# A change to a kernel

A Trainium2 kernel in raw Bass. Each change is traced through the code before it is run; then its result is given, and at the end why.

## The inputs

From the reference program:

~~~python
D_MODEL = 2048
BATCH = 1
SEQ = 256
DEPTH = 1
DEC_BATCH = 8
DEC_SEQ = 1
PAST_LEN = 2048
PAGE_SIZE = 128
NSA_HEADS = 16
NSA_KV_HEADS = 2
NSA_GROUP = NSA_HEADS // NSA_KV_HEADS
NSA_DH = 64
CMP_BLOCK = 32
CMP_STRIDE = 16
CMP_SPAN = CMP_BLOCK // CMP_STRIDE
CMP_HIDDEN = 64
SEL_BLOCK = 64
SEL_TOPK = 16
SEL_FORCE = 1.0e6
NSA_WINDOW = 512
DIL_PAIRS = ((128, 1), (512, 4), (2048, 16))
DIL_GROUPS = len(DIL_PAIRS)
DIL_HPG = 4
DIL_HEADS = DIL_GROUPS * DIL_HPG
DIL_DH = 128
ROPE_THETA = 500000.0
ROPE_FRACTION = 4
RMS_EPS = 1e-6
D_FF = ((8 * D_MODEL + 3 * 256 - 1) // (3 * 256)) * 256
Q_BLOCK = 128
NEG_INF = -1e30
NSA_Q_W = NSA_HEADS * NSA_DH
NSA_KV_W = 3 * 2 * NSA_KV_HEADS * NSA_DH
NSA_GATE_W = 3 * NSA_HEADS
DIL_QKV_W = 3 * DIL_HEADS * DIL_DH
MERGE_W = 2 * D_MODEL
PROJ_W = NSA_Q_W + NSA_KV_W + NSA_GATE_W + DIL_QKV_W + MERGE_W
DIL_OUT_W = DIL_HPG * DIL_DH
kernel_name = 'adaln_nsa_dilated_parallel_decoder_step'
~~~

The reference program's inputs, by name, type and shape:

~~~text
x_prompt: float32 [1, 256, 2048]
x_sample: float32 [8, 1, 2048]
cache_cmp_kv: float32 [1, 160, 128, 2, 2, 64]
cache_sel_kv: float32 [1, 160, 128, 2, 2, 64]
cache_win_kv: float32 [1, 8, 512, 2, 2, 64]
cache_dil1_kv: float32 [1, 8, 128, 2, 4, 128]
cache_dil2_kv: float32 [1, 8, 512, 2, 4, 128]
cache_dil3_kv: float32 [1, 8, 2048, 2, 4, 128]
page_table: int32 [8, 16]
c_prompt: float32 [1, 2048]
c_sample: float32 [8, 2048]
w_ada: float32 [1, 2048, 12288]
b_ada: float32 [1, 12288]
norm1_g: float32 [1, 2048]
w_in: float32 [1, 2048, 10544]
cmp_w1: float32 [1, 2, 32, 64, 64]
cmp_w2: float32 [1, 2, 64, 64]
cmp_pe: float32 [1, 2, 32, 64]
w_br_nsa: float32 [1, 1024, 2048]
w_br_dil: float32 [1, 512, 2048]
w_out: float32 [1, 2048, 2048]
norm2_g: float32 [1, 2048]
w_gate: float32 [1, 2048, 5632]
w_up: float32 [1, 2048, 5632]
w_down: float32 [1, 5632, 2048]
normf_g: float32 [2048]
~~~

## The kernel

This version passes the check below. Parts that the changes do not touch are left out, as marked.

~~~python
from contextlib import ExitStack
import numpy as np
import concourse.bass as bass
import concourse.mybir as mybir
from concourse.alu_op_type import AluOpType as ALU
F32 = mybir.dt.float32
F32R = mybir.dt.float32r
I32 = mybir.dt.int32
U32 = mybir.dt.uint32
ACT = mybir.ActivationFunctionType
AX = mybir.AxisListType
P = 128
D = 2048
KT = D // P
RD = 32
TP, B = 256, 8
# ... lines 17 to 26 left out
WIN = 512
DIL = ((128, 1), (512, 4), (2048, 16))
NG, HG, DD = 3, 4, 128
DHEADS = NG * HG
# ... lines 31 to 35 left out
C_MERGE = C_DIL + 3 * DHEADS * DD
PROJ_W = C_MERGE + 2 * D
CW = 256
SLOT = KT * CW
# ... lines 40 to 107 left out
class Signal:
    def __init__(self, sem, seen):
        self.sem, self.seen, self.marks, self.n = sem, seen, {}, 0
    def mark(self, *key, by=1):
        self.n += by
        if key:
            assert key not in self.marks, key
            self.marks[key] = self.n
        return self.sem, by
    def at(self, *key):
        if self.seen is None:
            return self.sem, 1
        return self.sem, self.seen[key]
# ... lines 121 to 137 left out
def program(nc, i_, o_, ctx, seen):
    signals = {}
    def sem(name):
        return ctx.enter_context(nc.semaphore(name))
# ... lines 142 to 144 left out
    WORDS = 53192
    mem_at = -(-nc.sbuf_base // 32) * 32
    mem = ctx.enter_context(nc.sbuf_tensor("mem", [P, WORDS], F32))
# ... lines 148 to 153 left out
    def part(words, at=None):
        a = top[0] if at is None else at
        if at is None:
            top[0] += -(-words // 8) * 8
        assert a + words <= WORDS, (a + words, WORDS)
        return mem[:, a:a + words]
# ... lines 160 to 166 left out
    ident, ones = const("ident"), const("ones")
# ... lines 168 to 183 left out
    def slot(s, k=KT, n=CW):
        a = ring0 + s * SLOT if s < 3 else fourth
        return piece(a, SLOT, F32)[:, 0:k * n].rearrange("p (k n) -> p k n", n=n)
# ... lines 187 to 241 left out
    late = mem[:, at0 + 1540:at0 + 2352]
# ... lines 243 to 246 left out
    qn = mem[:, at0:at0 + 384].rearrange("p (j r) -> p j r", r=RD)
    Pn = mem[:, at0 + 384:at0 + 768].rearrange("p (g h r) -> p g h r", g=NG, h=HG)
    oR = wide[:, 0:B * P].rearrange("p (b f) -> p b f", f=P)
    win = mem[:, at0:at0 + 1024].rearrange("p (u t f) -> p u t f", u=2, t=4)
    oRd = mem[:, at0 + 768:at0 + 768 + P]
    prod = mem[:, region + KT * T:region + (KT + 4) * T].rearrange("p (j t) -> p j t", t=T)
    xs8 = rstd[:, 0:B].unsqueeze(1)
    mT = mem[:, region:region + KT * T].rearrange("p (j t) -> p j t", t=T)
    fT = mem[:, region:region + FT * T].rearrange("p (j t) -> p j t", t=T)
    fourth = region + FT * T
    assert fourth + SLOT <= WORDS
    spare = fourth + SLOT
    dead_consts = CONST["cos_nsa"][0]
    def tiles_at(*runs):
# ... lines 261 to 270 stand in the diff
    m_low = tiles_at((region, KT))
    KD = FT // 4
    down_high = [spare, spare + KD * P, dead_consts, dead_consts + KD * P]
    f_high = tiles_at((hT0, 16), (oN0, 12), (spare + 2 * KD * P, 16))
# ... lines 275 to 282 left out
    c_rows = mem[:, region:region + D]
    c_silu = mem[:, region + D:region + 2 * D]
    x_tm = mem[:, region + 2 * D:region + 4 * D].rearrange("p (q f) -> p q f", q=QT)
    x_ts = mem[:, region + 4 * D:region + 5 * D]
    vec_rows = mem[:, region + 5 * D:region + 5 * D + 2 * P].rearrange("p (u f) -> p u f", u=2)
    assert region + 5 * D + 512 <= fourth
    ada_row = tmp.rearrange("p j t -> p (j t)")[:, 0:1024].rearrange("p (u n) -> p u n", u=2)
    y_tm, y_ts = x_tm, x_ts
    pages = ctx.enter_context(nc.sbuf_tensor("pages", [P, B], I32))
    runs = ctx.enter_context(nc.sbuf_tensor("runs", [P, B], U32))
    bank = [ctx.enter_context(nc.psum_tensor(f"bank{n}", [P, 512], F32)) for n in range(8)]
    const_loaded = sem("const_loaded")
    rows_loaded = sem("rows_loaded")
    loaded = [signal(f"slot{s}_loaded") for s in range(4)]
    pe_, act_, dve_ = signal("pe_step"), signal("act_step"), signal("dve_step")
# ... lines 298 to 306 left out
    caches_copied = signal("caches_copied")
    ada_in = [signal(f"ada_weights{s}_in") for s in range(4)]
# ... lines 309 to 314 left out
    ff_high, ff_low, ff_half = sem("ffn_high_parts"), sem("ffn_low_parts"), sem("ffn_halves_used")
    nf_sq, nf_used = sem("last_norm_squares"), sem("last_norm_squares_used")
    dn_high, dn_low, dn_half = sem("down_high_parts"), sem("down_low_parts"), sem("down_halves_used")
    dn_t, dn_kept = sem("down_products"), sem("down_kept")
    w_ld = {ph: [sem(f"{ph}_loaded{s}") for s in range(4)] for ph in ("merge", "wout", "ffn", "down")}
    w_ada, w_in, w_out = i_["w_ada"][0], i_["w_in"][0], i_["w_out"][0]
# ... lines 321 to 326 left out
    TILES = [("gate", 0)] + [(("k", "v")[j % 2], j // 2) for j in range(6)] + [("q", j) for j in range(8)] \
        + [(k, h) for k in ("dq", "dk", "dv") for h in range(DHEADS)]
    NT = len(TILES)
# ... lines 330 to 342 left out
    LASTN = NT - 1
    UNITS = [("n", qt, h) for h in range(H) for qt in range(QT)] + [("d", qt, h) for h in range(HG) for qt in range(QT)]
    NU = len(UNITS)
    def blocks(u):
# ... lines 347 to 353 left out
        return [(g * W + kb * P, P, tmV[:, kb, g * HG + h, :]) for g in range(NG) for kb in range(qt + 1)]
    block = ctx.enter_context(nc.Block())
    @block.sync
    def _(sp):
        sp.dma_start(c_all, i_["const"][:, 0:CONST_P]).then_inc(const_loaded, 16)
        sp.dma_start(c_rows[0:1, :], i_["c_prompt"]).then_inc(rows_loaded, 16)
        sp.dma_start(c_rows[1:1 + B, :], i_["c_sample"]).then_inc(rows_loaded, 16)
        sp.dma_start(vec_rows[0:96, 0, :], i_["b_ada"][0].rearrange("(j f) -> j f", f=P)).then_inc(rows_loaded, 16)
        for n, v in enumerate((i_["norm1_g"][0], i_["norm2_g"][0], i_["normf_g"])):
# ... lines 363 to 384 stand in the diff
                w1 = i_["cmp_w1"][0].rearrange("s (m l) d e -> (l d) s m e", l=2)
                for s in range(2):
                    for j in range(2):
                        sp.dma_start(w1p[:, s, :, j, :], w1[:, s, 8 * j:8 * j + 8, :]).then_inc(rows_loaded, 16)
# ... lines 389 to 400 stand in the diff
        sp.dma_start(before_c, i_["const"][:, before_at:eye_at]).then_inc(sample_const, 16)
        for u in range(5 * B):
            s, b, kind = u % 3, u % B, u // B
            flat = slot(s).rearrange("p k n -> p (k n)")
            if kind in (1, 2):
# ... lines 406 to 410 left out
                sp.dma_start(win[:, w], i_["cache_win_kv"][0, b].rearrange("(p t) s h d -> p t s (h d)", t=4)[:, :, kv])\
                    .then_inc(*win_in[w].mark("use", u, by=16))
            elif kind >= 3:
                sp.wait_ge(*pe_.at("used", u - 3))
                kv = kind - 3
                for g, (w, d) in enumerate(DIL):
                    src = i_[f"cache_dil{g + 1}_kv"][0, b].rearrange("(n r) s h d -> n r s (h d)", r=d)[:, 0, kv]
                    sp.dma_start(flat[:, g * 512:(g + 1) * 512], src)\
                        .then_inc(*loaded[s].mark(*(("use", u) if g == 2 else ()), by=16))
# ... lines 420 to 422 left out
        def merge_load(s, col):
            if s < 2:
                sp.dma_start(slot(s), rows(w_in, bass.ds(col, CW))).then_inc(w_ld["merge"][s], 16)
            else:
                sp.dma_start(slot(2)[:, 0:8, :], rows(w_bn, slice(0, CW))).then_inc(w_ld["merge"][2], 16)
                sp.dma_start(slot(2)[:, 8:12, :], rows(w_bd, slice(0, CW))).then_inc(w_ld["merge"][2], 16)
        for s in range(3):
            sp.wait_ge(*pe_.at("used", 5 * B - 1 - (5 * B - 1 - s) % 3))
            merge_load(s, (C_MERGE, C_MERGE + D, 0)[s])
        with sp.Fori(1, 8) as i:
            cols = [sp.snap(i * CW + C_MERGE), sp.snap(i * CW + (C_MERGE + D))]
# ... lines 434 to 437 left out
        for i in range(2):
            for s in range(4):
# ... lines 440 to 444 left out
                sp.dma_start(slot(s), rows(w_out, slice((4 * i + s) * CW, (4 * i + s + 1) * CW))).then_inc(w_ld["wout"][s], 16)
        for s in range(4):
            sp.wait_ge(wo_half, 10 + 2 * s)
            sp.dma_start(slot(s), rows((w_gate, w_up)[s % 2], bass.ds((s // 2) * CW, CW))).then_inc(w_ld["ffn"][s], 16)
        with sp.Fori(1, 11) as i:
            cols = [sp.snap(i * (2 * CW)), sp.snap(i * (2 * CW) + CW)]
            for s in range(4):
                sp.wait_ge(ff_half, i * 8 + (2 * s - 6))
                sp.dma_start(slot(s), rows((w_gate, w_up)[s % 2], bass.ds(cols[s // 2], CW)))\
                    .then_inc(w_ld["ffn"][s], 16)
        def down_load(s, col):
            sp.dma_start(slot(s, KD), w_down[s * KD * P:(s + 1) * KD * P, col].rearrange("(k p) n -> p k n", p=P))\
                .then_inc(w_ld["down"][s], 16)
        for s in range(4):
            sp.wait_ge(ff_half, 80 + 2 * s + 2)
            down_load(s, bass.ds(0, CW))
        with sp.Fori(1, 8) as i:
            col = sp.snap(i * CW)
            for s in range(4):
                sp.wait_ge(dn_half, i * 8 + (2 * s - 6))
                down_load(s, bass.ds(col, CW))
        for k in range(0, KT, 4):
            sp.wait_ge(*act_.at("y", k + 2))
            sp.wait_ge(*dve_.at("y", k + 3))
            cols = slice(k * P, (k + 4) * P)
            sp.dma_start(o_["y_prompt"][0].rearrange("(q p) f -> p q f", p=P)[:, :, cols], y_tm[:, :, cols])\
                .then_inc(*outs_stored.mark(by=16))
        sp.dma_start(o_["y_sample"].rearrange("b o f -> (b o) f"), y_ts[0:B, :]).then_inc(*outs_stored.mark("y", by=16))
        sp.wait_ge(*outs_stored.at("y"))
        sp.wait_ge(*caches_copied.at("all"))
# ... lines 475 to 477 left out
    @block.gpsimd
    def _(pool):
        def gathers(uses):
# ... lines 481 to 515 stand in the diff
        mm, turn = nc.tensor.matmul, nc.tensor.transpose
        pe.wait_ge(const_loaded, 16)
        pe.wait_ge(rows_loaded, 8 * 16)
        pe.wait_ge(*dve_.at("silu"))
        for k in range(KT):
            last = turn(bank[0][:, 9 * k:9 * k + 9], c_silu[0:9, k * P:(k + 1) * P], ident[0:9, 0:9])
        last.then_inc(*pe_.mark("siluT"))
        turn(bank[1][:, 0:96], vec_rows[0:96, 0, :], ident[0:96, 0:96])
        turn(bank[1][:, 96:144], vec_rows[0:48, 1, :], ident[0:48, 0:48]).then_inc(*pe_.mark("vecT"))
        for k in range(KT):
# ... lines 526 to 528 left out
            for q in range(QT):
                turn(z[:, q * P:(q + 1) * P], x_tm[:, q, k * P:(k + 1) * P], ident)
            turn(z[:, TP:T], x_ts[0:B, k * P:(k + 1) * P], ident[0:B, 0:B]).then_inc(*pe_.mark("xT", k))
        pe.wait_ge(*dve_.at("siluP"))
        pe.wait_ge(*dve_.at("vecT"))
        pe.wait_ge(*dve_.at("xT", KT - 1))
# ... lines 535 to 561 stand in the diff
        for k in range(KT):
            stat("n1", k)
        pe.wait_ge(*act_.at("h", "n1"))
        pe.wait_ge(*dve_.at("h", "n1"))
        def rope(n):
# ... lines 567 to 572 left out
            mm(bank[4 + n % 2][:, 0:T], const("rot_nsa" if kind in "kq" else "rot_dil"), tmp[:, n % 3, :],
# ... lines 574 to 577 left out
        def token_major(n):
# ... lines 579 to 583 left out
            for q in range(QT):
                turn(bank[6 + n % 2][:, q * P:(q + 1) * P], source(n)[:, q * P:(q + 1) * P], ident)
            turn(bank[6 + n % 2][0:B, TP:TP + P], source(n)[:, TP:T], ident).then_inc(*pe_.mark("tm", n))
        for n in range(NT + 2):
            if n < NT:
# ... lines 589 to 601 left out
                last.then_inc(*pe_.mark("acc", n))
            if n == 1:
# ... lines 604 to 606 left out
                turn(bank[6][0:B, 128:176], tmp[0:48, 0, TP:T], ident[0:48, 0:48]).then_inc(*pe_.mark("gateT"))
# ... lines 608 to 614 left out
        def compress_turns(tag, pairs, kTc, nt):
            for sh in range(4):
                for half in range(max(1, nt // 4)):
                    i = sh * max(1, nt // 4) + half
                    for t in range(min(nt, 4)):
                        tt = half * 4 + t
                        src = pairs[:, tt, sh * P:(sh + 1) * P]
# ... lines 622 to 654 left out
        pe.wait_ge(*dve_.at("roped", NT - DHEADS - 1))
        compress_turns("p", pairsP, kTcP, 1)
        compress("p", kTcP, 1)
        def scores(u):
# ... lines 659 to 662 left out
            if kind == "n":
                kv, g = h // G, h % G
                r = slice(kv * DH, (kv + 1) * DH)
                q = qK[r, g, qt * P:(qt + 1) * P]
                for br in range(2):
                    mm(bank[0][:, br * W:(br + 1) * W], q, kT[r, br + 1, 0:W], start=True, stop=True)
                mm(bank[1][:, 0:NBP], q, kcP[r, 0:NBP], start=True, stop=True).then_inc(*pe_.mark("s", u))
            else:
                for g in range(NG):
                    z = bank[0][:, g * W:(g + 1) * W] if g < 2 else bank[1][:, 0:W]
                    last = mm(z, dqk[:, g * HG + h, qt * P:(qt + 1) * P], dqk[:, DHEADS + g * HG + h, 0:W], start=True, stop=True)
                last.then_inc(*pe_.mark("s", u))
        def probs(u):
# ... lines 676 to 678 left out
            for n, (c, k, _) in enumerate(blocks(u)):
                last = turn(bank[2 + n // 4][0:k, (n % 4) * P:(n % 4 + 1) * P], E[:, u % 2, c:c + k], ident)
            last.then_inc(*pe_.mark("pt", u))
        def pv(u):
# ... lines 683 to 689 left out
            for n, (c, k, v) in enumerate(bl):
                last = mm(out, v, PT[0:k, n * P:(n + 1) * P], start=(n == 0), stop=(n == len(bl) - 1))
            last.then_inc(*pe_.mark("pv", u))
        pe.wait_ge(*act_.at("kvc", "p"))
        pe.wait_ge(*dve_.at("kvc", "p"))
        pe.wait_ge(*act_.at("tm", LASTN))
# ... lines 696 to 705 stand in the diff
        NX = 4 * B
        for x in range(NX + 2):
            if x < NX:
                b, kv, eighth = x // 4, x % 4 // 2, x % 2
                if x % 4 == 0:
                    pe.wait_ge(*pages_in[b % 3].at("use", b))
                for half, e in enumerate((act_, dve_)):
                    if x >= 2:
                        pe.wait_ge(*e.at("cx", x - 2))
                    for t in range(4):
                        last = turn(bank[4 + 2 * (x % 2) + half][:, t * P:(t + 1) * P],
                                    slot(b % 3)[:, 8 * eighth + 4 * half + t, kv * P:(kv + 1) * P], ident)
# ... lines 718 to 720 left out
            if x >= 2 and x % 2 == 0:
# ... lines 722 to 724 left out
                for sh in (2 * kv, 2 * kv + 1):
                    for l in range(8):
                        last = mm(bank[b % 2][:, sh * P:(sh + 1) * P], w1p[:, kv, l, :, :].rearrange("p j e -> p (j e)"),
                                  KS[:, sh * 1024 + l * P:sh * 1024 + (l + 1) * P], start=(l == 0), stop=(l == 7))
                last.then_inc(*pe_.mark("hid" if kv else "hx", b))
            if x >= 5 and (x - 5) % 4 == 0 and (x - 5) // 4 < B:
# ... lines 731 to 733 left out
                for h in range(2):
                    mm(bank[2][h * 64:(h + 1) * 64, 0:NBS], w2[0:64, 0, :], gl[:, h, 0:NBS], start=True, stop=True)
                for h in range(2):
                    last = mm(bank[2][0:NBS, P + h * 64:P + (h + 1) * 64], gl[:, 2 + h, 0:NBS], w2[0:64, 1, :], start=True, stop=True)
                last.then_inc(*pe_.mark("kvc", b))
            if x >= 6 and (x - 6) % 4 == 0 and (x - 6) // 4 < B - 1:
                b = (x - 6) // 4
                pe.wait_ge(*act_.at("kvc", b))
                mm(bank[3][:, 0:NBS], qbd[:, b, :], kcS[:, 0:NBS], start=(b == 0), stop=(b == B - 1)).then_inc(*pe_.mark("cs", b))
        b = B - 1
        pe.wait_ge(*act_.at("kvc", b))
        mm(bank[3][:, 0:NBS], qbd[:, b, :], kcS[:, 0:NBS], start=False, stop=True).then_inc(*pe_.mark("cs", b))
        pe.wait_ge(*dve_.at("cp"))
        mm(bank[0][0:H, 0:NBS], const("group"), pcmp[:, 0:NBS], start=True, stop=True).then_inc(*pe_.mark("imp"))
        pe.wait_ge(*dve_.at("cpg"))
        turn(bank[1][0:NBS, 0:P], pcmp[:, 0:NBS], ident).then_inc(*pe_.mark("cpt"))
        pe.wait_ge(*dve_.at("sel"))
        mm(bank[0][:, 256:256 + NSEL], const("spread")[0:H, :], sel[0:H, 0, :], start=True, stop=True).then_inc(*pe_.mark("spread"))
# ... lines 752 to 797 left out
        for b in range(B):
# ... lines 799 to 809 left out
            mm(out, ptc[0:NBS, rows_b], vcS[0:NBS, b, :], start=False, stop=True).then_inc(*pe_.mark("pvS", b))
# ... lines 811 to 866 left out
        turn(bank[1][:, 0:RD], oRd[0:RD, :], ident[0:RD, 0:RD]).then_inc(*pe_.mark("oTd"))
# ... lines 868 to 919 left out
        def ffn(i, first):
            for s in range(4):
# ... lines 922 to 926 left out
                for f in range(2):
                    pe.wait_ge(ff_low, i * 8 + (2 * s + f + 1))
                    split_products(bank[2 * s + f][:, 0:T], slot_at(s), ffn_high[(2 * s + f) % 4], f, KT, h_high, h_low,
                                   True, True, "h_low" if first and s == f == 0 else None).then_inc(ff_half, 1)
# ... lines 931 to 933 left out
        def down(i, u, first, very_first=False):
            if not first:
                pe.wait_ge(dn_kept, i * 4 + (2 * u - 2))
            for s in range(4):
                for f in range(2):
                    pe.wait_ge(dn_low, i * 16 + (8 * u + 2 * s + f + 1))
                    split_products(bank[2 * u + f][:, 0:T], slot_at(s), down_high[(2 * s + f) % 4], f, KD,
                                   f_high[s * KD:(s + 1) * KD], f_low[s * KD:(s + 1) * KD], s == 0, s == 3,
                                   f"f_low{s}" if very_first and f == 0 else None).then_inc(dn_half, 1)
        def last_stat(i, u, start=False, stop=False):
            for f in range(2):
                pe.wait_ge(nf_sq, i * 4 + (2 * u + f + 1))
                mm(bank[7][:, 0:T], ones, tmp[:, 2 * u + f, :], start=(start and f == 0), stop=(stop and f == 1)).then_inc(nf_used, 1)
# ... lines 947 to 955 left out
        for k in range(KT):
# ... lines 957 to 960 left out
            for q in range(QT):
                turn(z[:, q * P:(q + 1) * P], hT[:, k, q * P:(q + 1) * P], ident)
            turn(z[0:B, TP:TP + P], hT[:, k, TP:T], ident).then_inc(*pe_.mark("y", k))
# ... lines 964 to 970 left out
    def _(act):
        A, cp = nc.scalar.activation, nc.scalar.copy
        act.wait_ge(rows_loaded, 8 * 16)
        A(c_silu[0:9, :], c_rows[0:9, :], ACT.Sigmoid).then_inc(*act_.mark("sig"))
# ... lines 975 to 985 stand in the diff
            if gate is None:
                return
            for k in range(KT):
                act.wait_ge(*dve_.at("hs", tag, k))
                A(hT[:, k, 0:TP], hT[:, k, 0:TP], ACT.Identity, bias=modT[:, gate * KT + k, 0:1])\
                    .then_inc(*act_.mark(*(("h", tag) if k == KT - 1 else ("h", tag, k))))
        def weights_high(n):
            act.wait_ge(*proj_in[n % 4].at("proj", n))
# ... lines 994 to 1000 stand in the diff
        act.wait_ge(*dve_.at("h", "n1"))
        for k in range(KT):
            act.wait_ge(*(act_.at("h", "n1", k) if k < KT - 1 else act_.at("h", "n1")))
            cp(half_tile(n1_high[k]), hT[:, k, :]).then_inc(*act_.mark("n1_high", k))
        tiles = dict(enumerate(TILES))
        stores = [0, 0]
        def tm(n):
# ... lines 1008 to 1013 left out
            if kind in "kv":
                dst, row = tmN[:, :, 2 * j + (kind == "v"), :], 2 * j + (kind == "v")
            elif kind == "dv":
                dst, row = tmV[:, :, j, :], 6 + DHEADS + j
            else:
# ... lines 1019 to 1021 left out
                dst, row = stage[:, u, :, (j % 2) * P:(j % 2 + 1) * P], 6 + j
            cp(dst, zq).then_inc(*act_.mark())
            cp(tmS[0:B, row, :], z[0:B, TP:TP + P]).then_inc(*act_.mark("tm", n))
            if kind == "dk" and j % 2:
                u, g, hh = (j // 2) % 2, j // HG, (j % HG) - 1
                act.wait_ge(*act_.last())
                o = o_[f"p_dil{g + 1}"][0, 0]
                if g == 0:
                    act.dma_start(o[:, 0, hh:hh + 2, :].rearrange("t h d -> t (h d)"), stage[:, u, 1, :])\
                        .then_inc(*stage_stored[u].mark(by=16))
                else:
                    act.dma_start(o[:, 0, hh:hh + 2, :].rearrange("(q p) h d -> p q (h d)", p=P), stage[:, u, :, :])\
                        .then_inc(*stage_stored[u].mark(*(("last",) if j >= DHEADS - 4 else ()), by=16))
            if kind == "v":
                act.wait_ge(*act_.last())
                name = ("cmp", "sel", "win")[j]
                act.dma_start(o_["p_" + name][0, 0].rearrange("(q p) s h d -> p q (s h d)", p=P),
                              tmN[:, :, 2 * j:2 * j + 2, :].rearrange("p q j f -> p q (j f)"))\
                    .then_inc(*(cmp_stored.mark("p_cmp", by=16) if j == 0 else rows_stored.mark(by=16)))
                dst = o_["s_" + name][0, :, 0] if j < 2 else o_["s_win"][0, :, WIN - 1]
                act.dma_start(dst.rearrange("b s h d -> b (s h d)"),
                              tmS[0:B, 2 * j:2 * j + 2, :].rearrange("p j f -> p (j f)")).then_inc(*rows_stored.mark(by=16))
            if kind == "dv" and j % HG == HG - 1:
# ... lines 1045 to 1047 left out
                if g == 0:
                    act.dma_start(o.rearrange("t h d -> t (h d)"), tmV[:, 1, 0:HG, :].rearrange("p j f -> p (j f)"))\
                        .then_inc(*rows_stored.mark(by=16))
                else:
                    act.dma_start(o.rearrange("(q p) h d -> p q (h d)", p=P),
                                  tmV[:, :, g * HG:(g + 1) * HG, :].rearrange("p q j f -> p q (j f)"))\
                        .then_inc(*rows_stored.mark(by=16))
                for kv in range(2):
                    r = 6 + kv * DHEADS + g * HG
                    act.dma_start(o_[f"s_dil{g + 1}"][0, :, DIL[g][0] - 1, kv].rearrange("b h d -> b (h d)"),
                                  tmS[0:B, r:r + HG, :].rearrange("p j f -> p (j f)"))\
                        .then_inc(*rows_stored.mark(*(("all",) if (g, kv) == (NG - 1, 1) else ()), by=16))
        for n in range(NT + 2):
            if n < NT:
                act.wait_ge(*pe_.at("acc", n))
# ... lines 1063 to 1073 left out
                cp(tmp[0:m, n % 3, :], bank[n % 4][0:m, 0:T]).then_inc(*act_.mark("raw", n))
# ... lines 1075 to 1085 left out
        def compress(tag, kTc, nt, kc):
            per = max(1, nt // 4)
            for i in range(0, 4 * per, 2):
# ... lines 1089 to 1091 left out
                cp(kTc[:, sh, half * 512:half * 512 + w], bank[4 + i % 2][:, 0:w]).then_inc(*act_.mark("ctr", tag, i))
# ... lines 1093 to 1100 left out
            cp(kc, bank[1][:, 0:nb]).then_inc(*act_.mark("kvc", tag))
# ... lines 1102 to 1104 left out
        cp(peb[0:64, :], bank[3][0:64, 0:2]).then_inc(*act_.mark("peb"))
        compress("p", kTcP, 1, kcP[:, 0:NBP])
        def pt_copy(u):
# ... lines 1108 to 1119 left out
            for n, (o, s) in enumerate(marks):
                cp(o, s).then_inc(*act_.mark(*(("pt", u) if n == len(marks) - 1 else ())))
        def o_copy(u):
# ... lines 1123 to 1125 left out
            if kind == "n":
                r = slice((h % 2) * DH, (h % 2 + 1) * DH)
                cp(oN[r, h // 2, qt * P:(qt + 1) * P], z[r, 0:P]).then_inc(*act_.mark("o", u))
            else:
                cp(oD[:, h, qt * P:(qt + 1) * P], z[:, 0:P]).then_inc(*act_.mark("o", u))
        for u in range(NU + 2):
            if u < NU:
                kind, qt, h = UNITS[u]
                W = P * (qt + 1)
                act.wait_ge(*dve_.at("nm", u))
                e = E[:, u % 2, :]
                if kind == "n":
# ... lines 1138 to 1143 left out
                    A(e[:, 0:3 * W], e[:, 0:3 * W], ACT.Exp, bias=small[:, 8 * (u % 2):8 * (u % 2) + 1], scale=SC_D,
                      accum_out=small[:, 16 + 8 * (u % 2):17 + 8 * (u % 2)]).then_inc(*act_.mark("e", u))
            if 1 <= u <= NU:
# ... lines 1147 to 1152 stand in the diff
            if x < NX:
                act.wait_ge(*pe_.at("cx", x, 0))
                for h, l in PARTS:
                    cp(pair_columns(x, 0, h, l), turned_tokens(x, 0, h, l)).then_inc(*act_.mark(*(("cx", x) if (h, l) == (1, 1) else ())))
            if x >= 4 and x % 4 == 0:
                b = x // 4 - 1
                act.wait_ge(*pe_.at("hid", b))
                cp(cbsh[0:64].rearrange("p (j n) -> p j n", j=4)[:, :, 0:NBS],
# ... lines 1161 to 1164 left out
            if x >= 5 and x % 4 == 1:
                b = x // 4 - 1
                act.wait_ge(*pe_.at("kvc", b))
                cp(kcS[:, 0:NBS], bank[2][:, 0:NBS]).then_inc(*act_.mark())
                cp(vcS[0:NBS, b, :], bank[2][0:NBS, P:2 * P]).then_inc(*act_.mark("kvc", b))
# ... lines 1170 to 1173 left out
        cp(ptc[0:NBS, :], bank[1][0:NBS, 0:P]).then_inc(*act_.mark("cpt"))
        for y in range(0, 5 * B, 2):
            act.wait_ge(*pe_.at("ky", y))
            cp(KS[:, (y % 8) * 512:(y % 8 + 1) * 512], bank[4 + y % 3][:, :]).then_inc(*act_.mark("ky", y))
        act.wait_ge(*dve_.at("sm"))
        for br, (a, z) in enumerate(((0, 2056), (2056, 2576))):
            A(SS[:, a:z], SS[:, a:z], ACT.Exp, bias=small[:, 10 + br:11 + br], scale=SC_N,
              accum_out=small[:, 12 + br:13 + br]).then_inc(*act_.mark(*(("se",) if br else ())))
        for i in (0, 2, 4):
            act.wait_ge(*pe_.at("spt", i))
            cp(PTn[:, 4 * i:4 * i + 4, :].rearrange("p j r -> p (j r)"), bank[5 + i % 3][:, :]).then_inc(*act_.mark("pt", "s", i))
        act.wait_ge(*pe_.at("pvS", B - 1))
        for n in range(2):
            cp(oR[0:H, 4 * n:4 * n + 4, :].rearrange("p b f -> p (b f)"), bank[n][0:H, :]).then_inc(*act_.mark())
# ... lines 1188 to 1194 left out
        for z in range(0, NG * B, 2):
            act.wait_ge(*pe_.at("kz", z))
            cp(KS[:, (z % 8) * 512:(z % 8 + 1) * 512], bank[5 + z % 3][:, :]).then_inc(*act_.mark("kz", z))
# ... lines 1198 to 1204 left out
        cp(oRd[0:RD, :], bank[0][0:RD, 0:P]).then_inc(*act_.mark("oRd"))
        act.wait_ge(*pe_.at("oTd"))
        cp(oD[:, :, TP:T], bank[1][:, 0:RD].rearrange("p (b h) -> p h b", b=B)).then_inc(*act_.mark("oD"))
        def high(a, buffer, f, k_tiles, done):
            raw = piece(a, SLOT, F32)[:, 0:k_tiles * CW].rearrange("p (k n) -> p k n", n=CW)[:, :, f * P:(f + 1) * P]
            cp(half_chunk(buffer, k_tiles), raw).then_inc(done, 1)
# ... lines 1211 to 1216 left out
        def merge(i, first):
            for s in range(3):
                act.wait_ge(w_ld["merge"][s], i * (32 if s == 2 else 16) + (32 if s == 2 else 16))
                for f in range(2):
# ... lines 1221 to 1224 left out
                    if first and n in (0, 2):
                        for k in range(KT) if n == 0 else range(KT, KT + 12):
                            cp(half_tile(x_high[k]), xs[k]).then_inc(*act_.mark("x_high", k))
                if s == 0 and not first:
                    act.wait_ge(mg_half, i * 6)
                    act.dma_start(slot(2)[:, 0:8, :], rows(w_bn, bass.ds(i * CW, CW))).then_inc(w_ld["merge"][2], 16)
                    act.dma_start(slot(2)[:, 8:12, :], rows(w_bd, bass.ds(i * CW, CW))).then_inc(w_ld["merge"][2], 16)
# ... lines 1232 to 1241 left out
        for n in range(16):
# ... lines 1243 to 1250 left out
            if n == 0:
                act.wait_ge(mg_half, 48)
                for k in range(KT):
                    act.wait_ge(mg_kept, k + 1)
                    cp(half_tile(x_high[k]), mT[:, k, :]).then_inc(*act_.mark("m_high", k))
# ... lines 1256 to 1262 left out
        for k in range(KT):
            act.wait_ge(*(act_.at("h", "n2", k) if k < KT - 1 else act_.at("h", "n2")))
            act.wait_ge(*dve_.at("h", "n2"))
            cp(half_tile(h_high[k]), hT[:, k, :]).then_inc(*act_.mark("h_high", k))
        def ffn(i, first):
            for s in range(4):
                act.wait_ge(w_ld["ffn"][s], i * 16 + 16)
                for f in range(2):
# ... lines 1271 to 1273 left out
                    if not first or n >= 4:
                        act.wait_ge(ff_half, i * 8 + (n - 3))
# ... lines 1276 to 1279 left out
                for f in range(2):
                    act.wait_ge(ff_half, i * 8 + (2 * g + f + 1))
# ... lines 1282 to 1287 left out
        def down(i, u, very_first=False):
            for s in range(4):
                act.wait_ge(w_ld["down"][s], i * 32 + (16 * u + 16))
                for f in range(2):
                    n = 2 * s + f
                    if not very_first or n >= 4:
                        act.wait_ge(dn_half, i * 16 + (8 * u + n - 3))
                    high(slot_at(s), down_high[n % 4], f, KD, dn_high)
                    if very_first and f == 0:
                        for k in range(KD):
                            cp(half_tile(f_high[s * KD + k]), fT[:, s * KD + k, :]).then_inc(*act_.mark(f"f_high{s}", k))
        act.wait_ge(ff_half, 88)
# ... lines 1300 to 1306 left out
        for k in range(0, KT, 2):
            act.wait_ge(*pe_.at("y", k))
            z = bank[k % 8]
            cp(y_tm[:, :, k * P:(k + 1) * P], z[:, 0:TP].rearrange("p (q f) -> p q f", q=QT)).then_inc(*act_.mark())
            cp(y_ts[0:B, k * P:(k + 1) * P], z[0:B, TP:TP + P]).then_inc(*act_.mark("y", k))
    @block.vector
    def _(dve):
# ... lines 1314 to 1317 left out
        v.memset(siluP, 0.0).then_inc(*dve_.mark("siluP_clear"))
# ... lines 1319 to 1325 left out
        v.tensor_copy(siluP[:, :, 0:9], bank[0][:, 0:KT * 9].rearrange("p (k c) -> p k c", c=9)).then_inc(*dve_.mark("siluP"))
        for k in range(1, KT, 2):
            dve.wait_ge(*pe_.at("xT", k))
# ... lines 1329 to 1342 stand in the diff
            if k >= 4:
                dve.wait_ge(*pe_.at("sq", tag, k - 4))
            v.tensor_tensor(tmp[:, k % 4, :], xT[:, k, :], xT[:, k, :], ALU.mult).then_inc(*dve_.mark("sq", tag, k))
        def norm(tag, g, shift):
# ... lines 1347 to 1353 left out
            v.tensor_scalar(rstd, bank[7][:, 0:T], 1.0 / D, EPS, ALU.mult, ALU.add).then_inc(*dve_.mark("ms", tag))
# ... lines 1355 to 1383 left out
        for n in range(NT):
# ... lines 1385 to 1408 left out
            else:
                dst = {"k": lambda: kT[:, j, :], "dq": lambda: dqk[:, j, :], "dk": lambda: dqk[:, DHEADS + j, :]}[kind]()
                v.tensor_tensor(dst, rt[:, 0, :], rt[:, 1, :], ALU.add).then_inc(*dve_.mark("roped", n))
# ... lines 1412 to 1435 left out
        v.scalar_tensor_tensor(out=runs[:], in0=pages[:], scalar=8.0, in1=const("part8").broadcast_to([P, B]),
                               op0=ALU.mult, op1=ALU.add).then_inc(*dve_.mark("runs"))
        dve.wait_ge(*pe_.at("acc", NT - 1))
# ... lines 1439 to 1441 left out
        for u in range(NU):
# ... lines 1443 to 1474 left out
            else:
# ... lines 1476 to 1480 left out
                dve.wait_ge(*dve_.last())
                link(v.tensor_tensor(mx[:, 0:1], mx[:, 0:1], mx[:, 1:2], ALU.max))
                v.tensor_scalar(nm[:, 0:1], mx[:, 0:1], -SC_D, None, ALU.mult).then_inc(*dve_.mark("nm", u))
# ... lines 1484 to 1489 stand in the diff
        v.memset(qbd, 0.0).then_inc(*dve_.mark())
        v.memset(imp[0:H, :], 0.0).then_inc(*dve_.mark())
        link(v.memset(qfull, 0.0))
        q16 = qfull.rearrange("p (b h) -> p b h", h=H)
        for kv in range(2):
            r = slice(kv * DH, (kv + 1) * DH)
# ... lines 1496 to 1524 left out
        v.tensor_scalar(pcmp[:, 0:NBS], pcmp[:, 0:NBS], small[:, 2:3], None, ALU.mult).then_inc(*dve_.mark("cp"))
# ... lines 1526 to 1537 left out
        before = const("before")[0:H].rearrange("p (j i) -> p j i", i=NSEL)
# ... lines 1539 to 1570 left out
        v.tensor_scalar(SS[:, 2056:2576], SS[:, 2056:2576], small[:, 13:14], None, ALU.mult).then_inc(*dve_.mark("sp"))
# ... lines 1572 to 1678 left out
        def hidden(i, g):
            dve.wait_ge(ff_half, i * 8 + (2 * g + 4))
# ... lines 1681 to 1710 left out
        def down_residual(c, kept_before, squares_before=True):
            i, u = c
            dve.wait_ge(dn_half, i * 16 + (8 * u + 8))
# ... lines 1714 to 1722 left out
        def down(i, u, before, kept_before=True, very_first=False, squares_before=True):
# ... lines 1724 to 1749 left out
def kernel(**inputs):
# ... lines 1751 to 1753 left out
    for _ in range(2):
# ... lines 1755 to 1757 left out
        ins["const"] = nc.dram_tensor("in_const", (P, CONST_W), F32, kind="ExternalInput").ap()
# ... lines 1759 to 1765 left out
~~~

## The check

Each version is built for the chip and then run in the instruction-level simulator with its race detector on. The run must end, and the outputs must be finite and agree with the reference within bounds. A version can fail by a data race, a semaphore race, a deadlock, NaN or inf, wrong values, a read of memory that it has not written, or a refusal by the build. The simulator fills memory that was never written with NaN and refuses most reads of bytes that still belong to an earlier tile.

## Change 1, to the kernel above

~~~diff
--- before.py
+++ after.py
@@ -261,10 +261,16 @@
         return [a + j * T for a, n in runs for j in range(n)]
     ffn_high = [spare, spare + 2048, spare + 4096 + 4 * T, dead_consts]
     h_high = tiles_at((oN0, 12), (spare + 4096, 4))
-    siluP = mem[:, spare:spare + KT * 32].rearrange("p (k c) -> p k c", c=32)
+    siluP = part(KT * 32).rearrange("p (k c) -> p k c", c=32)
     ADA_PARTS, ADA_K = 6, 2
     ADA_STEPS = KT // ADA_K
     NA = ADA_PARTS * ADA_STEPS
+    ADA_FIRST = 2
+    NA1 = ADA_FIRST * ADA_STEPS
+    def ada_slot(a):
+        return a % 4 if a < NA1 else (a - NA1) % 3
+    def ada_banks(part_):
+        return (bank[part_ % 2], bank[2 + part_ % 2]) if part_ < ADA_FIRST else (bank[6], bank[7])
     merge_high, wout_high = ffn_high[0:3], ffn_high[3:] + ffn_high[0:3]
     x_high = tiles_at((region + (KT + 4) * T, 24), (spare + 4096, 4))
     x_low = tiles_at((hT0, KT), (oN0, 12))
@@ -363,22 +369,24 @@
             sp.dma_start(vec_rows[KT * n:KT * (n + 1), 1, :], v.rearrange("(j f) -> j f", f=P)).then_inc(rows_loaded, 16)
         sp.dma_start(x_tm, i_["x_prompt"][0].rearrange("(q p) f -> p q f", p=P)).then_inc(rows_loaded, 16)
         sp.dma_start(x_ts[0:B, :], i_["x_sample"].rearrange("b o f -> (b o) f")).then_inc(rows_loaded, 16)
-        for a in range(NA):
+        def ada_load(a):
             part_, step = a // ADA_STEPS, a % ADA_STEPS
+            sp.dma_start(slot(ada_slot(a), ADA_K, D),
+                         w_ada[step * ADA_K * P:(step + 1) * ADA_K * P, part_ * D:(part_ + 1) * D].rearrange("(k p) n -> p k n", p=P))\
+                .then_inc(*ada_in[ada_slot(a)].mark("w", a, by=16))
+        for a in range(NA1):
             if a >= 4:
                 sp.wait_ge(*pe_.at("ada", a - 4))
-            sp.dma_start(slot(a % 4, ADA_K, D),
-                         w_ada[step * ADA_K * P:(step + 1) * ADA_K * P, part_ * D:(part_ + 1) * D].rearrange("(k p) n -> p k n", p=P))\
-                .then_inc(*ada_in[a % 4].mark("w", a, by=16))
+            ada_load(a)
         for c, (col, n) in enumerate(CHUNKS):
             if c < 4:
-                sp.wait_ge(*pe_.at("ada", NA - 4 + c // 2))
+                sp.wait_ge(*pe_.at("ada", NA1 - 4 + c // 2))
             else:
                 sp.wait_ge(*pe_.at("acc", c - 4))
             sp.dma_start(chunk_piece(chunk_low(c), c, F32), rows(w_in, slice(col, col + n))).then_inc(*proj_in[c % 4].mark("proj", c, by=16))
             if c == 3:
                 sp.wait_ge(*dve_.at("x_in"))
-                sp.wait_ge(*pe_.at("ada", NA - 1))
+                sp.wait_ge(*pe_.at("ada", NA1 - 1))
                 for j in range(8):
                     sp.dma_start(pages[j:P:8, :], i_["page_table"].rearrange("b n -> n b"),
                                  allow_slow_non_contiguous=True).then_inc(pages_loaded, 16)
@@ -389,12 +397,18 @@
                 sp.dma_start(w2[0:64], i_["cmp_w2"][0].rearrange("s e d -> e s d")).then_inc(rows_loaded, 16)
                 sp.dma_start(peT[:, 0:32], i_["cmp_pe"][0].rearrange("s (m l) d -> (l d) (s m)", l=2),
                              allow_slow_non_contiguous=True).then_inc(rows_loaded, 16)
+        sp.wait_ge(*pe_.at("acc", NT - 1))
+        for a in range(NA1, NA1 + 3):
+            ada_load(a)
         sp.wait_ge(*pe_.at("tm", LASTN))
         sp.wait_ge(*cmp_stored.at("p_cmp"))
         for l in range(2):
             sp.dma_start(pairsP[:, 0, :].rearrange("p (j l d) -> p j l d", j=4, l=2)[:, :, l, :],
                          o_["p_cmp"][0, 0].rearrange("(n l) s h d -> n l (s h) d", l=2)[:, l])\
                 .then_inc(*pairs_loaded.mark(*(("p",) if l else ()), by=16))
+        for a in range(NA1 + 3, NA):
+            sp.wait_ge(*pe_.at("ada", a - 3))
+            ada_load(a)
         sp.wait_ge(*dve_.at("sample_q"))
         before_at, eye_at = CONST["before"][0], CONST["eye"][0]
         sp.dma_start(c_sample, i_["const"][:, CONST_P:before_at]).then_inc(sample_const, 16)
@@ -481,35 +495,38 @@
             for u in uses:
                 s, b = u % 3, u % B
                 if u < 3:
-                    pool.wait_ge(*pe_.at("acc", NT - 1))
+                    pool.wait_ge(*pe_.at("ada", (NA - 2, NA - 1, NA - 3)[u]))
                 else:
                     pool.wait_ge(*pe_.at("used", u - 3))
                 flat = slot(s).rearrange("p k n -> p (k n)")
                 src = i_[("cache_cmp_kv", "cache_sel_kv")[min(u // B, 1)]][0].rearrange("n (j t) s h d -> (n j) (t s h d)", j=8)
                 pool.indirect_dma_start(flat, None, src, bass.IndirectOffsetOnAxis(runs[:, b:b + 1], 0))\
                     .then_inc(*pages_in[s].mark("use", u, by=16))
-        for name, n in (("dil3", 2048), ("dil2", 512), ("dil1", 128), ("win", WIN)):
+        def copies(name, n, c, parts=1):
             src, dst = i_[f"cache_{name}_kv"][0], o_[f"s_{name}"][0]
+            f = "t s h d -> (t s h d)"
+            a, z = src[c, 1:n].rearrange(f), dst[c, 0:n - 1].rearrange(f)
+            a, z = a.rearrange("(q n) -> q n", q=16), z.rearrange("(q n) -> q n", q=16)
+            w = a.shape[1] // parts
+            return [(z[:, i * w:(i + 1) * w], a[:, i * w:(i + 1) * w]) for i in range(parts)]
+        for c in range(B // 2):
+            for eighth, (z, a) in enumerate(copies("dil3", 2048, c, 8)):
+                pool.wait_ge(*pe_.at("acc", 3 + (8 * c + eighth) * (NT - 4) // 32))
+                pool.dma_start(z, a).then_inc(*caches_copied.mark(by=16))
+        pool.wait_ge(*dve_.at("runs"))
+        gathers(range(3 * B))
+        for c in range(B // 2, B):
+            for eighth, (z, a) in enumerate(copies("dil3", 2048, c, 8)):
+                pool.wait_ge(ff_half, 2 + (8 * (c - B // 2) + eighth) * 84 // 32)
+                pool.dma_start(z, a).then_inc(*caches_copied.mark(by=16))
+        for c in range(B):
+            for z, a in copies("dil2", 512, c):
+                pool.wait_ge(dn_half, 1 + 7 * c)
+                pool.dma_start(z, a).then_inc(*caches_copied.mark(by=16))
+        for name, n in (("dil1", 128), ("win", WIN)):
             for c in range(B):
-                if (name, c) == ("dil3", B // 2):
-                    pool.wait_ge(*dve_.at("runs"))
-                    gathers(range(3))
-                if (name, c) == ("dil2", 0):
-                    gathers(range(3, 3 * B))
-                if name == "dil2":
-                    pool.wait_ge(ff_half, 4 + 8 * c)
-                f = "t s h d -> (t s h d)"
-                a, z = src[c, 1:n].rearrange(f), dst[c, 0:n - 1].rearrange(f)
-                a, z = a.rearrange("(q n) -> q n", q=16), z.rearrange("(q n) -> q n", q=16)
-                parts = 8 if name == "dil3" else 1
-                w = (n - 1) * 2 * HG * DD // 16 // parts if name == "dil3" else None
-                for eighth in range(parts):
-                    if name == "dil3" and c < B // 2:
-                        pool.wait_ge(*pe_.at("acc", 3 + (8 * c + eighth) * (NT - 4) // 32))
-                    elif name == "dil3":
-                        pool.wait_ge(*pe_.at("s", (8 * (c - B // 2) + eighth) * NU // 36))
-                    cols = slice(eighth * w, (eighth + 1) * w) if w else slice(None)
-                    pool.dma_start(z[:, cols], a[:, cols])\
+                for z, a in copies(name, n, c):
+                    pool.dma_start(z, a)\
                         .then_inc(*caches_copied.mark(*(("all",) if (name, c) == ("win", B - 1) else ()), by=16))
     @block.tensor
     def _(pe):
@@ -535,27 +552,27 @@
         pe.wait_ge(*act_.at("xT", KT - 2))
         def ada(a):
             part_, step = a // ADA_STEPS, a % ADA_STEPS
-            if step == 0 and part_ >= 2:
-                pe.wait_ge(*act_.at("ada_row", part_ - 2))
-            pe.wait_ge(*ada_in[a % 4].at("w", a))
+            if step == 0 and part_ > ADA_FIRST:
+                pe.wait_ge(*act_.at("ada_row", part_ - 1))
+            pe.wait_ge(*ada_in[ada_slot(a)].at("w", a))
             for k in range(ADA_K):
                 for j in range(4):
-                    last = mm(bank[part_ % 2][32 * j:32 * j + 32, :], siluP[:, step * ADA_K + k, :],
-                              slot(a % 4, ADA_K, D)[:, k, j * 512:(j + 1) * 512],
+                    last = mm(ada_banks(part_)[0][32 * j:32 * j + 32, :], siluP[:, step * ADA_K + k, :],
+                              slot(ada_slot(a), ADA_K, D)[:, k, j * 512:(j + 1) * 512],
                               start=(step == k == 0), stop=(step == ADA_STEPS - 1 and k == ADA_K - 1))
             last.then_inc(*pe_.mark("ada", a))
         def ada_turn(part_):
             pe.wait_ge(*act_.at("ada_row", part_))
-            if part_ >= 2:
-                pe.wait_ge(*dve_.at("mod", part_ - 2))
+            if part_ > ADA_FIRST:
+                pe.wait_ge(*dve_.at("mod", part_ - 1))
             for f in range(4):
-                last = turn(bank[2 + part_ % 2][:, f * P:(f + 1) * P], ada_row[:, part_ % 2, f * P:(f + 1) * P], ident)
+                last = turn(ada_banks(part_)[1][:, f * P:(f + 1) * P], ada_row[:, part_ % 2, f * P:(f + 1) * P], ident)
             last.then_inc(*pe_.mark("ada_turn", part_))
-        for a in range(NA):
+        for a in range(NA1):
             ada(a)
             if a >= ADA_STEPS and a % ADA_STEPS == 1:
                 ada_turn(a // ADA_STEPS - 1)
-        ada_turn(ADA_PARTS - 1)
+        ada_turn(ADA_FIRST - 1)
         def stat(tag, k):
             pe.wait_ge(*dve_.at("sq", tag, k))
             mm(bank[7][:, 0:T], ones, tmp[:, k % 4, :], start=(k == 0), stop=(k == KT - 1)).then_inc(*pe_.mark("sq", tag, k))
@@ -696,10 +713,14 @@
         for u in range(NU + 2):
             if u < NU:
                 scores(u)
+            if NA1 + u < NA:
+                ada(NA1 + u)
             if 1 <= u <= NU:
                 probs(u - 1)
             if u >= 2:
                 pv(u - 2)
+            if u >= ADA_STEPS + 1 and u % ADA_STEPS == 1 and u <= NA - NA1 + 1:
+                ada_turn(ADA_FIRST + u // ADA_STEPS - 1)
         pe.wait_ge(sample_const, 32)
         pe.wait_ge(*act_.at("o", NU - 1))
         pe.wait_ge(*dve_.at("sample_q"))
@@ -975,11 +996,13 @@
         for k in range(0, KT, 2):
             act.wait_ge(*pe_.at("xT", k))
             cp(xT[:, k, :], bank[2 + k % 4][:, 0:T]).then_inc(*act_.mark("xT", k))
-        for part_ in range(ADA_PARTS):
+        def ada_out(part_):
             act.wait_ge(*pe_.at("ada", (part_ + 1) * ADA_STEPS - 1))
             if part_ >= 2:
                 act.wait_ge(*pe_.at("ada_turn", part_ - 2))
-            cp(ada_row[:, part_ % 2, :], bank[part_ % 2][:, :]).then_inc(*act_.mark("ada_row", part_))
+            cp(ada_row[:, part_ % 2, :], ada_banks(part_)[0][:, :]).then_inc(*act_.mark("ada_row", part_))
+        for part_ in range(ADA_FIRST):
+            ada_out(part_)
         def norm(tag, gate):
             act.wait_ge(*dve_.at("ms", tag))
             A(rstd, rstd, ACT.Sqrt).then_inc(*act_.mark("root", tag))
@@ -994,7 +1017,7 @@
             if n >= 2:
                 act.wait_ge(*pe_.at("acc", n - 2))
             cp(chunk_piece(chunk_high(n), n, F32R), chunk_piece(chunk_low(n), n, F32)).then_inc(*act_.mark("w_high", n))
-        act.wait_ge(*pe_.at("ada", NA - 1))
+        act.wait_ge(*pe_.at("ada", NA1 - 1))
         weights_high(0)
         weights_high(1)
         norm("n1", 0)
@@ -1147,6 +1170,8 @@
                 pt_copy(u - 1)
             if u >= 2:
                 o_copy(u - 2)
+            if u >= ADA_STEPS and u % ADA_STEPS == 0 and u <= NA - NA1:
+                ada_out(ADA_FIRST + u // ADA_STEPS - 1)
         act.wait_ge(*dve_.at("sample_q"))
         NX = 4 * B
         for x in range(NX + 3):
@@ -1329,14 +1354,16 @@
             v.tensor_copy(xT[:, k, :], bank[2 + k % 4][:, 0:T]).then_inc(*dve_.mark("xT", k))
         dve_.marks["x_in",] = dve_.n
         dve.wait_ge(*dve_.at("vecT"))
-        for part_ in range(ADA_PARTS):
+        def ada_mod(part_):
             j16 = slice(part_ * KT, (part_ + 1) * KT)
             dve.wait_ge(*pe_.at("ada_turn", part_))
             v.tensor_tensor(modT[:, j16, :].rearrange("p (j f) c -> p j f c", f=4),
-                            bank[2 + part_ % 2][:, :].rearrange("p (f j c) -> p j f c", f=4, j=4)[:, :, :, 0:9],
+                            ada_banks(part_)[1][:, :].rearrange("p (f j c) -> p j f c", f=4, j=4)[:, :, :, 0:9],
                             biasT[:, j16].rearrange("p (j f) -> p j f", f=4).unsqueeze(3).broadcast_to([P, 4, 4, 9]), ALU.add)\
                 .then_inc(*dve_.mark("mod", part_))
-        dve.wait_ge(*dve_.at("mod", ADA_PARTS - 1))
+        for part_ in range(ADA_FIRST):
+            ada_mod(part_)
+        dve.wait_ge(*dve_.at("mod", ADA_FIRST - 1))
         dve.wait_ge(*act_.at("xT", KT - 2))
         dve.wait_ge(*dve_.at("xT", KT - 1))
         def square(tag, k):
@@ -1484,6 +1511,8 @@
                 dve.wait_ge(*act_.at("e", u))
                 link(v.reciprocal(den[:, 0:1], den[:, 0:1]))
                 v.tensor_scalar(e[:, 0:3 * W], e[:, 0:3 * W], den[:, 0:1], None, ALU.mult).then_inc(*dve_.mark("p", u))
+            if u >= ADA_STEPS + 2 and u % ADA_STEPS == 2 and u <= NA - NA1 + 2:
+                ada_mod(ADA_FIRST + u // ADA_STEPS - 1)
         dve.wait_ge(*pe_.at("pv", NU - 1))
         dve.wait_ge(*rows_stored.at("all"))
         dve.wait_ge(*cmp_stored.at("p_cmp"))
~~~

### Trace

1. Hunks in order.
 - `siluP` moves from `spare` to `part(KT * 32)`, 512 words. New: `ADA_FIRST = 2`, `NA1`, `ada_slot`, `ada_banks`.
 - SP: `ada_load`; the first loop runs to `NA1`; waits on `NA - 4` and `NA - 1` become `NA1 - 4` and `NA1 - 1`.
 - SP: loads NA1..NA1+2 follow `acc` NT-1; the rest follow the `pairsP` loads.
 - Pool: gathers 0..2 wait on `ada`; the dil3, dil2, dil1 and win copies are regrouped on `acc`, `ff_half` and `dn_half`.
 - PE: `ada` and `ada_turn` use the new banks and waits; both also run inside the attention loop.
 - ACT: `ada_out`, called twice early, then in the attention loop. The early `NA - 1` wait becomes `NA1 - 1`.
 - DVE: `ada_mod`, likewise.

2. Constants. D = 2048 gives KT = 16, so ADA_STEPS = 8, NA = 48, NA1 = 16. The decoder has 16 NSA heads, HG = 4 and QT = 2 (TP = 256), so NU = 32 + 8 = 40. The late work is a = 16..47, four parts 2..5, one step for each PE trip u = 0..31.

3. `siluP`. The move keeps it live through attention. Does it fit, and clear of `region`? `part` asserts `a + words <= WORDS`. The starting `top[0]` and the definition of `region` are left out, so the total cannot be formed. This stays open and carries no verdict. Its columns are still written by `siluP_clear` and `v.tensor_copy(siluP[:, :, 0:9], ...)`, and PE waits on `dve_.at("siluP")`.

4. Slots. `ada_slot(16), (17), (18)` are 0, 1, 2. Their loads wait on `pe_.at("acc", NT - 1)`, which is after the last projection matmul has read the ring. That is the same wait the old gathers used for these slots. Load 19 overwrites slot 0 after `ada` 16; load 47 takes slot 1 after `ada` 44. Slot 0 last holds a = 46 (30 % 3 = 0), slot 1 holds 47, slot 2 holds 45. The tuple `(NA - 2, NA - 1, NA - 3)[u]` is 46, 47, 45, so each gather waits for the right reader.

5. Can one wait on `ada_in[0]` be met by another load? Slot 0 receives a = 0, 4, 8, 12, then 16, 19 and so on. Each load follows the PE step that waited for the full count of the one before on that semaphore. The Trainium skill's DMA page warns against two DMAs in flight sharing a semaphore; here only one is in flight per semaphore.

6. Pool. The largest `ff_half` wait is 2 + 31 * 84 // 32 = 83, against 88 awaited elsewhere by ACT. The largest `dn_half` wait is 1 + 49 = 50, against 64 increments (8 columns, 8 each). A dil3 piece is 2047 * 1024 / 16 / 8 = 16376 elements in each of its 16 rows, as before. The last `caches_copied` mark is still `("win", B - 1)`, so the total of 88 * 16 is unchanged.

7. Early parts 0 and 1. Parts use banks 0 and 1, turns use banks 2 and 3. `part_ > ADA_FIRST` is false, and neither bank pair repeats within these two parts. The turns' banks 2 and 3 were drained before: PE waits on `dve_.at("xT", KT - 1)` and `act_.at("xT", KT - 2)`. The first norm needs modT parts 0 and 1 only, as DVE's wait on `mod` 1 shows.

8. Late banks. Parts 2..5 accumulate in bank 6 and turn into bank 7. Both were the token-major banks `bank[6 + n % 2]`; PE passes `act_.at("tm", LASTN)` before the attention loop. Scores use banks 0 and 1 and probability turns 2 and 3. The bank of `pv` is left out.

9. The late schedule, engine by engine.
 - PE trip u: `scores(u)`, `ada(16 + u)`, `probs(u - 1)`, `pv(u - 2)`, then perhaps `ada_turn`.
 - ACT trip u: wait `nm` u, exponentials, `pt_copy(u - 1)`, `o_copy(u - 2)`, then perhaps `ada_out`.
 - `ada_out(2)` falls on ACT trip 8, `ada_turn(2)` on PE trip 9, `ada_mod(2)` on DVE trip 10. The last ones are trips 32, 33 and 34, inside the loops of 42, 42 and 40.

10. Trips u = 0..7. `ada(16)` to `ada(23)` are part 2; step 0 has `part_ > ADA_FIRST` as 2 > 2, false. Only `ada_in` is waited on. SP issues 19.. only after `pairsP`, whose data PE needed before this loop, so no circle forms here.

11. Trip u = 8 on PE. `scores(8)` is issued, then `ada(24)`: part_ = 3, step = 0, 3 > 2 is true, so `pe.wait_ge(*act_.at("ada_row", part_ - 1))` waits for `ada_row` 2. Can ACT deliver it while PE stands there?
 - `ada_row` 2 is marked by `ada_out(2)`. Its own wait, `pe_.at("ada", 23)`, is met by PE trip 7, and `part_ >= 2` needs `ada_turn` 0, long done.
 - On ACT's queue it stands behind `pt_copy(7)` and `o_copy(6)` of the same trip.
 - `pt_copy(7)` copies the turns that `probs(7)` makes, marked `pe_.mark("pt", u)`. `o_copy(6)` reads the output that `pv(6)` marks `("pv", u)`.
 - PE issues `probs(7)` and `pv(6)` in trip 8, both after `ada(24)`.

12. Could ACT overtake? The Trainium skill's PSUM page says the ScalarE queue is strict FIFO, so `ada_out(2)` cannot pass the copies ahead of it. MATMULs start in program order on PE, and the explicit wait holds its stream, so `probs(7)` cannot pass either. The wait lines inside `pt_copy` and `o_copy` are left out, but those copies consume results PE has not yet produced, so the passing code must make them wait. The `act_` count is also cumulative: the value at `ada_row` 2 includes the increments of `pt_copy(7)` and `o_copy(6)`.

13. The circle is therefore PE `ada(24)` → ACT `ada_row` 2 → ACT `pt_copy(7)` → PE `probs(7)`, which sits behind `ada(24)`. DVE and SP cannot break it: neither increments `act_` or issues `probs`. Trips 16 and 24 have the same shape for parts 4 and 5.

14. Remaining: `ada_row` lies in `tmp`, whose use during attention is not fully printed. DVE's `ada_mod` runs two trips after the row copy and waits on `ada_turn`; it adds no earlier circle.

15. Weighing. The deadlock at trip 8 holds on every schedule, since it follows from queue order alone. The placing of `siluP` and the unseen `pv` bank remain possibilities without evidence. The forecast is a hang in the attention loop.

Verdict before the run: it deadlocks (chance of passing: 4 in 100).

### Result

The version deadlocked.

~~~text
DeadlockException: Deadlock detected!
simulate(): machine quiescent with 5 timeline(s) still parked — deadlock:
  Core 0: ACT waits for PE, PE waits for ACT.
  The program has branches, so an instruction said to be still to come may never run.
  Core 0: ACT is stuck at I-10819 (EventSemaphore, just before kernel.py:1144): pe_step (Sem106) is 207 and must be >= 209. PE I-4208 (Matmult, kernel.py:560) would add 1, but comes 8 instructions after I-4200, where PE is stuck; 412 more instructions would add to it.
  Core 0: PE is stuck at I-4200 (EventSemaphore, just before kernel.py:560): act_step (Sem107) is 261 and must be >= 265. ACT I-10820 (TensorCopy, kernel.py:1144) would add 1, but comes 1 instruction after I-10819, where ACT is stuck; 525 more instructions would add to it.
  Core 0: DVE is stuck at I-12698 (EventSemaphore, just before kernel.py:1483): pe_step (Sem106) is 207 and must be >= 209. PE I-4208 (Matmult, kernel.py:560) would add 1, but comes 8 instructions after I-4200, where PE is stuck; 412 more instructions would add to it.
  Core 0: SP is stuck at I-241 (DMACopy, kernel.py:374): pe_step (Sem106) is 207 and must be >= 208. PE I-4208 (Matmult, kernel.py:560) would add 1, but comes 8 instructions after I-4200, where PE is stuck; 412 more instructions would add to it.
  Core 0: PL is stuck at I-605 (RegisterMove, just before kernel.py:503): pe_step (Sem106) is 207 and must be >= 299. PE I-4208 (Matmult, kernel.py:560) would add 1, but comes 8 instructions after I-4200, where PE is stuck; 412 more instructions would add to it.
~~~

## Trying a fix

Step 11 found this fault. The message agrees: PE stands before `ada(24)` for act_step 265 at 261, while ACT waits at line 1144 for pe_step 209, which `probs(7)` supplies after `ada(24)` gives 208. A repair must issue `probs` and `pv` before that wait, at every part boundary.

~~~diff
--- before.py
+++ after.py
@@ -714,10 +714,10 @@
             if u < NU:
                 scores(u)
-            if NA1 + u < NA:
-                ada(NA1 + u)
             if 1 <= u <= NU:
                 probs(u - 1)
             if u >= 2:
                 pv(u - 2)
+            if NA1 + u < NA:
+                ada(NA1 + u)
             if u >= ADA_STEPS + 1 and u % ADA_STEPS == 1 and u <= NA - NA1 + 1:
                 ada_turn(ADA_FIRST + u // ADA_STEPS - 1)
~~~

In trip 8 `probs(7)` and `pv(6)` now precede `ada(24)`, so ACT can finish its copies and mark `ada_row` 2; trips 16 and 24 follow suit. `ada_turn` still comes after its row, and the slot and `mod` waits keep their order. No total or space changes. The earlier trips raised no race over bank 6 or `siluP`. The first late use of `ada_row` in `tmp` and of bank 7 remains unproven and is the main risk. Chance of passing: 85 in 100.

The patched version passed the check.

The pass confirms that the waits now resolve in this order. The patched version was not run on a chip.

The move cures the fault and keeps the late parts in the attention loop. It gives up only `ada`'s place between `scores` and `probs`. The cause's "A repair must issue `probs` and `pv`" is too strong: `ada_out(2)` needs only `ada(23)` and `ada_turn` 0, so ACT could also be mended.

## Why change 1 failed

In-order queues need an order in which each wait's producer can come first. The rule comes from the code's waits and ScalarE's strict FIFO, named in step 12. Before the change, ACT wrote the rows in a loop of their own, with no attention copy ahead.

The kernel would hang on a chip too: the skill's hang page names an unsatisfiable set of semaphore waits as a cause.

The trace in hindsight. The forecast was right; steps 11 to 13 decided it.

Step 12 rested on left-out wait lines inside `pt_copy` and `o_copy`; the message's wait for 209 bears out the first. Step 4's reader of slot 0, a = 46, fits Pool's 299: from `ada(24)` at 208, 22 trips of four increments and three turns.

The open places, `siluP` in step 3, the `pv` bank in step 8 and `tmp` in step 14, stand unaltered in the patched version, which passed, so none fails the check there.

To carry over. When work is interleaved into a software-pipelined loop on several in-order engines, compare the order of each engine's waits and marks, across trips as well as within one: a wait placed before a producer on one engine must not need a mark queued behind that producer's consumer on another.
